# A change to a kernel

A Trainium2 kernel in Tile for eight cores. Each change is traced through the code before it is run; then its result is given, and at the end why.

## The reference

~~~python
import jax, jax.numpy as jnp
from jax import lax
import numpy as np
D_MODEL = 1024
BATCH = 1
SEQ = 512
DEPTH = 1
CHUNK = 64
PLE_DIM = 256
HEAD_DIM = 64
SWA_HEADS = 8
SWA_KV_HEADS = 2
SWA_GROUP = SWA_HEADS // SWA_KV_HEADS
WINDOW = 128
SWA_BLOCK = WINDOW
FOX_HEADS = 8
FOX_BLOCK = 128
D_FF = 4 * D_MODEL
N_BRANCH = 2
RMS_EPS = 1e-6
SWA_Q = SWA_HEADS * HEAD_DIM
SWA_KV = SWA_KV_HEADS * HEAD_DIM
FOX_W = FOX_HEADS * HEAD_DIM
GATE_W = N_BRANCH * D_MODEL
SPLIT_POINTS = tuple(np.cumsum([SWA_Q, SWA_KV, SWA_KV, FOX_W, FOX_W, FOX_W, FOX_HEADS]).tolist())
D_IN = SPLIT_POINTS[-1] + GATE_W
kernel_name = "hybrid_swa_sink_fox_gated_block"
def alibi_slopes(n_heads):
    return jnp.asarray(np.array([2.0 ** (-8.0 * (h + 1) / n_heads) for h in range(n_heads)], dtype=np.float32))
def rms_norm(x, g):
    x32 = x.astype(jnp.float32)
    y = x32 * lax.rsqrt(jnp.mean(jnp.square(x32), axis=-1, keepdims=True) + RMS_EPS)
    return (y * g.astype(jnp.float32)).astype(x.dtype)
def sliding_window_attention(q, k, v, sinks):
    B, S = q.shape[0], q.shape[1]
    nb = S // SWA_BLOCK
    SB = SWA_BLOCK
    qb = q.reshape(B, nb, SB, SWA_KV_HEADS, SWA_GROUP, HEAD_DIM)
    kb = k.reshape(B, nb, SB, SWA_KV_HEADS, HEAD_DIM)
    vb = v.reshape(B, nb, SB, SWA_KV_HEADS, HEAD_DIM)
    def band(t):
        prev = jnp.pad(t[:, :-1], ((0, 0), (1, 0), (0, 0), (0, 0), (0, 0)))
        return jnp.concatenate([prev, t], axis=2)
    k_band, v_band = band(kb), band(vb)
    s = jnp.einsum('bnqkgd,bnskd->bnkgqs', qb, k_band).astype(jnp.float32) * (HEAD_DIM ** -0.5)
    qi = jnp.arange(SB)[:, None] + SB
    si = jnp.arange(2 * SB)[None, :]
    chunk_diff = qi // CHUNK - si // CHUNK
    band_ok = (chunk_diff >= 0) & (chunk_diff <= WINDOW // CHUNK)
    real_key = (jnp.arange(nb)[:, None, None] > 0) | (si >= SB)[None]
    mask = band_ok[None] & real_key
    slopes = alibi_slopes(SWA_HEADS).reshape(SWA_KV_HEADS, SWA_GROUP)
    alibi = -slopes[:, :, None, None] * jnp.abs(qi - si).astype(jnp.float32)
    s = jnp.where(mask[None, :, None, None], s + alibi[None, None], -jnp.inf)
    sink = jnp.broadcast_to(sinks.astype(jnp.float32).reshape(SWA_KV_HEADS, SWA_GROUP)[None, None, :, :, None, None],
                            s.shape[:-1] + (1,))
    probs = jax.nn.softmax(jnp.concatenate([s, sink], axis=-1), axis=-1)[..., :-1]
    out = jnp.einsum('bnkgqs,bnskd->bnqkgd', probs.astype(v.dtype), v_band)
    return out.reshape(B, S, SWA_Q)
def forgetting_attention(q, k, v, f_logit):
    B, S = q.shape[0], q.shape[1]
    nb = S // FOX_BLOCK
    log_f = jax.nn.log_sigmoid(f_logit.astype(jnp.float32))
    c = jnp.cumsum(log_f, axis=1)
    c_k = c.transpose(0, 2, 1)
    kh = k.transpose(0, 2, 1, 3)
    vh = v.transpose(0, 2, 1, 3)
    q_blocks = q.reshape(B, nb, FOX_BLOCK, FOX_HEADS, HEAD_DIM).transpose(1, 0, 3, 2, 4)
    c_blocks = c.reshape(B, nb, FOX_BLOCK, FOX_HEADS).transpose(1, 0, 3, 2)
    k_pos = jnp.arange(S)
    scale = HEAD_DIM ** -0.5
    def one_block(args):
        qb, cq, n = args
        s = jnp.einsum('bhqd,bhsd->bhqs', qb, kh).astype(jnp.float32) * scale
        s = s + cq[..., None] - c_k[:, :, None, :]
        q_pos = n * FOX_BLOCK + jnp.arange(FOX_BLOCK)
        s = jnp.where((k_pos[None, :] <= q_pos[:, None])[None, None], s, -jnp.inf)
        probs = jax.nn.softmax(s, axis=-1)
        return jnp.einsum('bhqs,bhsd->bhqd', probs.astype(vh.dtype), vh)
    out = lax.map(one_block, (q_blocks, c_blocks, jnp.arange(nb, dtype=jnp.int32)))
    return out.transpose(1, 0, 3, 2, 4).reshape(B, S, FOX_W)
def setup_float32(seed: int = 0) -> dict:
    key = jax.random.key(0)
    ks = jax.random.split(key, 18)
    def dense(k, fan_in, fan_out):
        return jax.random.normal(k, (DEPTH, fan_in, fan_out), jnp.float32) * fan_in ** -0.5
    def gain(k, shape):
        return 1.0 + 0.02 * jax.random.normal(k, shape, jnp.float32)
    return {
        "x": jax.random.normal(ks[0], (BATCH, SEQ, D_MODEL), jnp.float32),
        "p": jax.random.normal(ks[1], (DEPTH, BATCH, SEQ, PLE_DIM), jnp.float32),
        "g_mix": gain(ks[2], (DEPTH, D_MODEL)),
        "w_in": dense(ks[3], D_MODEL, D_IN),
        "b_forget": 3.0 + 0.5 * jax.random.normal(ks[4], (DEPTH, FOX_HEADS), jnp.float32),
        "swa_sinks": 0.5 * jax.random.normal(ks[5], (DEPTH, SWA_HEADS), jnp.float32),
        "w_br_swa": dense(ks[6], SWA_Q, D_MODEL),
        "w_br_fox": dense(ks[7], FOX_W, D_MODEL),
        "w_mix_out": dense(ks[8], D_MODEL, D_MODEL),
        "g_mlp": gain(ks[9], (DEPTH, D_MODEL)),
        "w_ff1": dense(ks[10], D_MODEL, D_FF),
        "w_ff2": dense(ks[11], D_FF, D_MODEL),
        "g_ple": gain(ks[12], (DEPTH, D_MODEL)),
        "w_ple_gate": dense(ks[13], D_MODEL, D_MODEL),
        "w_ple_proj": dense(ks[14], PLE_DIM, D_MODEL),
        "g_final": gain(ks[15], (D_MODEL,)),
    }
def reference_float32(x, p, g_mix, w_in, b_forget, swa_sinks, w_br_swa, w_br_fox, w_mix_out,
              g_mlp, w_ff1, w_ff2, g_ple, w_ple_gate, w_ple_proj, g_final):
    B, S = x.shape[0], x.shape[1]
    h = x
    for i in range(DEPTH):
        u = rms_norm(h, g_mix[i])
        z = u @ w_in[i]
        q_a, k_a, v_a, q_b, k_b, v_b, f_b, gate_logits = jnp.split(z, SPLIT_POINTS, axis=-1)
        y_a = sliding_window_attention(
            q_a.reshape(B, S, SWA_HEADS, HEAD_DIM),
            k_a.reshape(B, S, SWA_KV_HEADS, HEAD_DIM),
            v_a.reshape(B, S, SWA_KV_HEADS, HEAD_DIM),
            swa_sinks[i]) @ w_br_swa[i]
        y_b = forgetting_attention(
            q_b.reshape(B, S, FOX_HEADS, HEAD_DIM),
            k_b.reshape(B, S, FOX_HEADS, HEAD_DIM),
            v_b.reshape(B, S, FOX_HEADS, HEAD_DIM),
            f_b + b_forget[i]) @ w_br_fox[i]
        gates = jax.nn.sigmoid(gate_logits).reshape(B, S, N_BRANCH, D_MODEL)
        mixed = gates[:, :, 0] * y_a + gates[:, :, 1] * y_b
        h = h + mixed @ w_mix_out[i]
        u = rms_norm(h, g_mlp[i])
        h = h + jnp.square(jax.nn.relu(u @ w_ff1[i])) @ w_ff2[i]
        ple_gate = jax.nn.sigmoid(rms_norm(h, g_ple[i]) @ w_ple_gate[i])
        h = h + ple_gate * (p[i] @ w_ple_proj[i])
    return rms_norm(h, g_final)
_drawn_inputs = setup_float32
def setup_float32(seed=0):
    import zlib
    import numpy as np
    out = dict(_drawn_inputs(seed))
    spreads = {}
    factors = {'g_mix': 7.913,
     'swa_sinks': 8.0,
     'g_mlp': 9.432,
     'g_ple': 200.0,
     'g_final': 23.847,
     'p': 8.0,
     'w_ple_gate': 8.0,
     'w_ple_proj': 8.0}
    for name, (base, spread) in spreads.items():
        noise = np.random.default_rng([zlib.crc32(name.encode()), seed]).standard_normal(out[name].shape)
        drawn = base * np.exp(spread * noise) if base else spread * noise
        out[name] = __import__('jax').numpy.asarray(drawn.astype(out[name].dtype))
    for name, factor in factors.items():
        out[name] = (out[name] * factor).astype(out[name].dtype)
    return out
def setup_inputs():
    return {k: jnp.asarray(v).astype(jnp.bfloat16) for k, v in setup_float32(0).items()}
def reference(**inputs):
    out = reference_float32(**{k: v.astype(jnp.float32) for k, v in inputs.items()})
    return jax.tree.map(lambda v: v.astype(jnp.bfloat16), out)
~~~

## The kernel

This version passes the check below.

~~~python
import concourse.bass as bass
from concourse import mybir
from concourse.libnrt import PhysicalAddress, get_dma_mask_from_physical, logical_to_physical_core_id
from concourse.masks import make_identity
BF = mybir.dt.bfloat16
F16 = mybir.dt.float16
F32 = mybir.dt.float32
AF = mybir.ActivationFunctionType
ALU = mybir.AluOpType
AX = mybir.AxisListType
ET = mybir.EngineType
ALL8 = ("core_a", "core_b", "hbm")
GROUPS = [list(range(8))]
EPS = 1e-6
NEG = -1e30
LNEXP = "natural_log_exp_and_others"
SIGM = "sigmoid_and_others"
def input_shard_spec():
    return {
        "p": (None, None, ALL8, None),
        "x": (None, ALL8, None),
        "b_forget": (None, ALL8),
        "swa_sinks": (None, ALL8),
        "w_ff1": (None, None, ALL8),
        "w_ff2": (None, ALL8, None),
    }
def kernel(tc, ins, outs):
    nc = tc.nc
    with (
        tc.sbuf_pool(name="sb", bufs=1) as sb,
        tc.sbuf_pool(name="wk", bufs=3) as wk,
        tc.psum_pool(name="ps", bufs=1) as pp,
        tc.manual_schedule(engines={ET.PE, ET.Activation, ET.DVE, ET.SP}),
    ):
        body(tc, nc, ins, outs[0], sb, wk, pp)
def body(tc, nc, ins, out, sb, wk, pp):
    V, S, G, T, D = nc.vector, nc.scalar, nc.gpsimd, nc.tensor, nc.sync
    def psA(name, dt=F32, shape=(128, 512)):
        return pp.tile(list(shape), dt, name=name, tag="A", bufs=4)
    def psB(name, dt=F32, shape=(128, 512)):
        return pp.tile(list(shape), dt, name=name, tag="B", bufs=2)
    def psC(name, dt=F32, shape=(128, 512)):
        return pp.tile(list(shape), dt, name=name, tag="C", bufs=2)
    def after(later, earlier):
        tc.add_manual_dep(later.ins, earlier.ins.name,
                          mybir.DependencyInfo(mybir.DependencyClass.Sync, mybir.DependencyReason.DATA),
                          reason="order of loads")
        return later
    S.preload_act_table_set(LNEXP)
    xo = sb.tile([64, 1024], BF, name="xo")
    S.dma_start(out=xo[:], in_=ins["x"][0])
    w_in = ins["w_in"][0].rearrange("(k p) n -> p k n", p=128)
    wf8 = sb.tile([128, 8, 8], BF, name="wf8")
    S.dma_start(out=wf8[:], in_=w_in[:, :, 2304:2312])
    graw = sb.tile([8, 4, 128], BF, name="graw")
    gnames = ("g_mix", "g_mlp", "g_ple", "g_final")
    def load_g(i):
        src = ins[gnames[i]][:] if i == 3 else ins[gnames[i]][0]
        return (S if i < 2 else D).dma_start(out=graw[:, i, :], in_=src.rearrange("(k p) -> k p", p=128))
    load_g(0)
    load_g(1)
    bfo = sb.tile([128, 1], BF, name="bfo")
    wbr = sb.tile([128, 8, 1024], BF, name="wbr", tag="big16")
    def load_br(h):
        D.dma_start(out=wbr[0:64, h:h + 2, :], in_=ins["w_br_swa"][0, h * 64:(h + 2) * 64].rearrange("(h d) n -> d h n", d=64))
        D.dma_start(out=wbr[64:128, h:h + 2, :], in_=ins["w_br_fox"][0, h * 64:(h + 2) * 64].rearrange("(h d) n -> d h n", d=64))
    pid = D.partition_id()
    QA, QB, KA, KB = (sb.tile([128, 512], F16, name=nm) for nm in ("QA", "QB", "KA", "KB"))
    sph = sb.tile([128, 4, 128], F16, name="sph")
    vz = sb.tile([128, 4, 3, 64], F16, name="vz")
    sinkc = sb.tile([128, 1], BF, name="sinkc")
    wq = sb.tile([128, 8, 128], BF, name="wq")
    wkk = sb.tile([128, 8, 128], BF, name="wkk")
    wv = sb.tile([128, 8, 128], BF, name="wv")
    wf = sb.tile([128, 8, 1], BF, name="wf")
    wg = sb.tile([128, 8, 256], BF, name="wg")
    kv = (pid // 4) * 64
    D.dma_start(out=wq[:, :, 0:64], in_=w_in[:, :, bass.ds(pid * 64, 64)])
    D.dma_start(out=wq[:, :, 64:128], in_=w_in[:, :, bass.ds(pid * 64 + 768, 64)])
    D.dma_start(out=wkk[:, :, 0:64], in_=w_in[:, :, bass.ds(kv + 512, 64)])
    D.dma_start(out=wkk[:, :, 64:128], in_=w_in[:, :, bass.ds(pid * 64 + 1280, 64)])
    zero = sb.tile([128, 512], BF, name="zero")
    V.memset(zero[:], 0.0)
    slopes = sb.tile([128, 8], F32, name="slopes")
    for h in range(8):
        V.memset(slopes[:, h:h + 1], 2.0 ** (-(h + 1)))
    islopes = sb.tile([128, 8], F32, name="islopes")
    for h in range(8):
        V.memset(islopes[:, h:h + 1], 2.0 ** (h + 1))
    pid_s = S.partition_id()
    myslope = sb.tile([128, 1], F32, name="myslope")
    onesb = sb.tile([128, 128], BF, name="onesb")
    V.memset(onesb[:], 1.0)
    eps = sb.tile([128, 1], F32, name="eps")
    V.memset(eps[:], EPS)
    ramp = sb.tile([128, 32], BF, name="ramp")
    V.tensor_tensor_scan(ramp[:], onesb[:, 0:32], zero[:, 0:32], 0.0, op0=ALU.add, op1=ALU.add)
    rampT = sb.tile([128, 32], BF, name="rampT")
    V.transpose(rampT[:], ramp[:])
    idb = sb.tile([128, 128], BF, name="idb")
    V.memset(idb[:], 0.0)
    for i in range(4):
        r = slice(32 * i, 32 * i + 32)
        V.tensor_tensor(idb[r, r], ramp[r, :], rampT[r, :], op=ALU.is_equal)
    def warm(n, w=512, ps=None):
        t = (ps or psB)("warm")
        for _ in range(n):
            T.matmul(t[:, 0:w], zero[:, 0:128], zero[:, 0:w], start=True, stop=True)
    warm(40, 64)
    xops = [psA("xops", BF, (128, 4, 64)) for _ in range(2)]
    for k in range(8):
        T.transpose(xops[k // 4][:, k % 4, :], xo[:, k * 128:(k + 1) * 128], idb[0:64, 0:64])
    gps = psC("gps", BF, (128, 4, 8))
    gT = sb.tile([128, 32], F32, name="gT")
    T.transpose(gps[:, 0, :], graw[:, 0, :], idb[0:8, 0:8])
    V.tensor_copy(gT[:, 0:8], gps[:, 0, :])
    def gB(i, k0, k1, w=64):
        return gT[:, 8 * i + k0:8 * i + k1].unsqueeze(2).to_broadcast([128, k1 - k0, w])
    def rstd_tail(sp, nm):
        ln = sb.tile([128, 64], F32, name="ln" + nm)
        S.activation(ln[:], sp[:], AF.Ln, bias=eps[:], scale=1.0 / 1024)
        r = sb.tile([128, 64], F32, name="r" + nm)
        S.activation(r[:], ln[:], AF.Exp, scale=-0.5)
        return r
    def stat_mm(sp, sq, k0, k1):
        for k in range(k0, k1):
            T.matmul(sp[:], onesb[:], sq[:, k, :], start=k == 0, stop=k == 7)
    H = ((0, 4), (4, 8))
    UA = ((0, 1), (1, 2), (2, 4), (4, 6), (6, 8))
    PIECES = ((0, 1), (1, 3), (3, 8))
    def norm_mul(nm, hg, r, pieces):
        u = []
        for i, (a, b) in enumerate(pieces):
            t = sb.tile([128, b - a, 64], F16, name=f"{nm}{i}")
            last = V.tensor_tensor(t[:], hg[:, a:b, :], r[:].unsqueeze(1).to_broadcast([128, b - a, 64]), op=ALU.mult)
            u.append(t)
        return u, last
    def gather_u(u, nm, tag, pieces):
        res = []
        for i, (a, b) in enumerate(pieces):
            t = sb.tile([128, b - a, 8, 64], F16, name=f"{nm}{i}", tag=f"{tag}{i}")
            with tc.collective(replica_groups=GROUPS, shared_outs=[t[:]], sems=1, stream=f"{nm}{i}") as cc:
                (recv,) = cc.sems
                inc = cc.remote_dma_broadcast_einops(t[:], u[i][:], remote_sem=recv, repeat="R p k f -> S p k R f")
                cc.wait_inc(recv, inc, acquire=[t[:]])
            res += [t[:, k] for k in range(b - a)]
        return res
    sq1 = sb.tile([128, 8, 64], BF, name="sq1")
    xg = sb.tile([128, 8, 64], F32, name="xg")
    ssp1 = psC("ssp1", F32, (128, 64))
    for i, (a, b) in enumerate(H):
        S.activation(sq1[:, a:b], xops[i][:], AF.Square)
        V.tensor_tensor(xg[:, a:b], xops[i][:], gB(0, a, b), op=ALU.mult)
        warm(1 if i else 3, 128)
        stat_mm(ssp1, sq1, a, b)
    r1 = rstd_tail(ssp1, "1")
    S.copy(myslope[:], slopes[:, bass.ds(pid_s, 1)])
    myislope = sb.tile([128, 1], F32, name="myislope")
    S.copy(myislope[:], islopes[:, bass.ds(pid_s, 1)])
    S.copy(wf[:], wf8[:, :, bass.ds(pid_s, 1)])
    xT = sb.tile([128, 8, 64], BF, name="xT")
    for i, (a, b) in enumerate(H):
        S.copy(xT[:, a:b], xops[i][:])
    u1, last_u1 = norm_mul("u1", xg, r1, UA)
    warm(18, 128)
    T.transpose(gps[:, 1, :], graw[:, 1, :], idb[0:8, 0:8])
    warm(2, 128)
    V.tensor_copy(gT[:, 8:16], gps[:, 1, :])
    ua = gather_u(u1, "ua", "ua", UA)
    def load_w(t, ap, k0, k1, dep=None, cs=slice(None)):
        r = ap.rearrange("(k p) n -> p k n", p=128)
        i = D.dma_start(out=t[:, k0:k1, cs], in_=r[:, k0:k1, cs])
        if dep is not None:
            after(i, dep)
    after(D.dma_start(out=bfo[:], in_=ins["b_forget"][:, :].to_broadcast([128, 1])), last_u1)
    (D.dma_start(out=wv[:, :, 0:64], in_=w_in[:, :, bass.ds(kv + 640, 64)]))
    D.dma_start(out=wv[:, :, 64:128], in_=w_in[:, :, bass.ds(pid * 64 + 1792, 64)])
    D.dma_start(out=sinkc[:], in_=ins["swa_sinks"][:, :].to_broadcast([128, 1]))
    for i in range(2):
        D.dma_start(out=wg[:, i * 4:i * 4 + 4, :], in_=w_in[:, i * 4:i * 4 + 4, bass.ds(pid * 256 + 2312, 256)])
    for i in range(2, 4):
        load_g(i)
    po = sb.tile([64, 256], BF, name="po")
    for h in range(0, 8, 2):
        load_br(h)
    wmix = sb.tile([128, 8, 1024], BF, name="wmix")
    for k in range(4):
        load_w(wmix, ins["w_mix_out"][0], k, k + 1)
    load_w(wmix, ins["w_mix_out"][0], 4, 5, cs=slice(0, 256))
    tri = sb.tile([128, 512], F16, name="tri")
    G.memset(tri[:], 1.0)
    G.affine_select(out=tri[:], in_=tri[:], compare_op=ALU.is_ge, fill=0.0, base=0,
                    pattern=[[1, 512]], channel_multiplier=-1)
    cmask = sb.tile([128, 128], BF, name="cmask")
    G.memset(cmask[:], 0.0)
    G.affine_select(out=cmask[:], in_=cmask[:], compare_op=ALU.is_ge, fill=NEG, base=0,
                    pattern=[[-1, 128]], channel_multiplier=1)
    dist = sb.tile([128, 256], F32, name="dist")
    G.iota(dist[:], [[-1, 256]], base=128, channel_multiplier=1, allow_small_or_imprecise_dtypes=True)
    idh = sb.tile([128, 128], F16, name="idh")
    V.tensor_copy(idh[:], idb[:])
    idq = sb.tile([128, 128], F16, name="idq")
    V.tensor_scalar(idq[:], idb[:], 1.0 / 256, None, op0=ALU.mult)
    dmask = sb.tile([128, 257], BF, name="dmask")
    V.scalar_tensor_tensor(dmask[:, 0:256], dist[:], -1.0, dist[:], op0=ALU.mult, op1=ALU.min)
    V.memset(dmask[0:64, 192:256], NEG)
    V.memset(dmask[64:128, 0:64], NEG)
    dslope = sb.tile([128, 128], BF, name="dslope")
    V.tensor_scalar(dslope[:], idb[:], myslope[:], None, op0=ALU.mult)
    losel = sb.tile([64, 1], F32, name="losel")
    V.memset(losel[:], 0.0)
    V.memset(losel[0:2, :], -1.0)
    V.memset(losel[0:1, :], 0.0)
    V.memset(sph[:], 0.0)
    G.memset(QB[0:64, :], 0.0)
    G.memset(QB[0:3, :], 1.0)
    G.memset(QA[64:128, :], 0.0)
    G.memset(KA[64:128, :], 0.0)
    G.memset(vz[:, :, 1, :], 0.0)
    LAND = ((1, 2), (2, 3), (3, 5), (5, 7), (7, 8))
    land = [sb.tile([64, b - a, 1024], BF, name=f"land{a}") for a, b in LAND]
    for t in land:
        G.memset(t[:], 0.0)
    qp = psA("qp")
    kp = psA("kp")
    def qk_mm(w, p, k0, k1):
        for k in range(k0, k1):
            T.matmul(p[:], w[:, k, :], ua[k], start=k == 0, stop=k == 7)
    def f_mm():
        for t in range(4):
            for k in range(8):
                T.matmul(fps[:, t:t + 1], ua[k][:, 2 * t:2 * t + 2, :], wf[:, k, :], start=k == 0, stop=k == 7)
    vps = {}
    def v_mm(i):
        p = psB("vps", F32, (128, 2, 128))
        for t in range(2):
            for k in range(8):
                T.matmul(p[:, t, :], ua[k][:, 4 * i + 2 * t:4 * i + 2 * t + 2, :], wv[:, k, :], start=k == 0, stop=k == 7)
        vps[i] = p
    def evac_half(eng, t, p, r, sc=1.0):
        r = slice(64 * r, 64 * r + 64)
        if eng is S:
            S.activation(t[r, :], p[r, :], AF.Copy, scale=sc)
        else:
            V.tensor_scalar(t[r, :], p[r, :], sc, None, op0=ALU.mult)
    fps = psC("fps", F32, (128, 4))
    lf, na, sp = (sb.tile([128, 4], F32, name=nm) for nm in ("lf", "na", "sp"))
    def sp_in():
        V.tensor_scalar(lf[:], fps[:], bfo[:], None, op0=ALU.add)
        V.scalar_tensor_tensor(na[:], lf[:], -1.0, lf[:], op0=ALU.mult, op1=ALU.min)
    def sp_act():
        S.activation(na[:], na[:], AF.Exp)
        S.activation(na[:], na[:], AF.Ln, bias=1.0)
    def sp_hi():
        V.scalar_tensor_tensor(sp[:], lf[:], 0.0, na[:], op0=ALU.min, op1=ALU.subtract)
        V.tensor_scalar(sph[:, :, 0:2], sp[:].unsqueeze(2).to_broadcast([128, 4, 2]), -1.0, None, op0=ALU.mult)
        V.scalar_tensor_tensor(sph[:, :, 2], sp[:], -1.0, sph[:, :, 0], op0=ALU.mult, op1=ALU.subtract)
    def v_out(eng, i):
        (S.copy if eng is S else V.tensor_copy)(vz[:, 2 * i:2 * i + 2, 0:3:2, :],
                                                vps[i][:].rearrange("p t (h d) -> p t h d", h=2))
    cps = psC("cps")
    chi = sb.tile([64, 512], F16, name="chi")
    def dec_mm():
        for t in range(4):
            T.matmul(cps[:, t * 128:512], sph[:, t, :], tri[:, 0:512 - t * 128], start=t == 0, stop=t == 3)
    def c_hi():
        S.copy(chi[:], cps[0:64, :])
    def c_lo():
        V.scalar_tensor_tensor(KB[0:64, :], chi[:], losel[:], cps[0:64, :], op0=ALU.mult, op1=ALU.add)
    oTs = []
    def oT_init(i):
        t = psC("oT")
        T.matmul(t[:, 256 * i:256 * i + 256], zero[:, 0:128], zero[:, 0:256], start=True, stop=False, skip_group_check=True)
        oTs.append(t)
    oS = sb.tile([128, 512], F16, name="oS")
    gsend = sb.tile([128, 2, 512], F16, name="gsend")
    class Unit:
        def __init__(self, half, n):
            self.half, self.n = half, n
            self.kb0 = (n - 1 if n else 0) if half == 0 else 0
            self.nk = n + 1 - self.kb0
            self.w = self.nk * 128
        def scores(self):
            qs = slice(self.n * 128, (self.n + 1) * 128)
            ks = slice(self.kb0 * 128, (self.n + 1) * 128)
            w = self.w
            s = self.s = psA("s")
            if self.half == 0:
                T.matmul(s[:, 0:w + 1], dslope[:], dmask[:, 256 - w:257], start=True, stop=False)
                T.matmul(s[:, 0:w], QA[:, qs], KA[:, ks], start=False, stop=True)
                self.we = w + 1
            else:
                T.matmul(s[:, 0:w], QB[:, qs], KB[:, ks], start=True, stop=False)
                T.matmul(s[:, w - 128:w], idb[:], cmask[:], start=False, stop=True)
                self.we = w
        def rmax(self):
            self.nm = wk.tile([128, 1], F32, name="nm", bufs=6)
            V.tensor_reduce(self.nm[:], self.s[:, 0:self.we], axis=AX.X, op=ALU.max, negate=True)
        def exp(self):
            self.P = wk.tile([128, 513], F16, name="P", bufs=6)
            self.rs = wk.tile([128, 1], F32, name="rs", bufs=6)
            S.activation(self.P[:, 0:self.we], self.s[:, 0:self.we], AF.Exp, bias=self.nm[:], accum_out=self.rs[:])
        def recip(self):
            self.rc = wk.tile([128, 1], F32, name="rc", bufs=8)
            V.reciprocal(self.rc[:], self.rs[:])
        def diag(self, eng):
            self.dr = wk.tile([128, 128], F16, name="dr", bufs=8)
            eng.tensor_scalar(self.dr[:], idh[:], self.rc[:], None, op0=ALU.mult)
        def trans(self):
            self.pt = psB("pt")
            for j in range(self.nk):
                T.matmul(self.pt[:, j * 128:(j + 1) * 128], self.P[:, j * 128:(j + 1) * 128], self.dr[:], start=True, stop=True)
        def evac(self, eng):
            self.PT = wk.tile([128, 512], F16, name="PT", bufs=8)
            (S.copy if eng is S else V.tensor_copy)(self.PT[:, 0:self.w], self.pt[:, 0:self.w])
        def pv(self):
            h, n = self.half, self.n
            for j in range(self.nk):
                T.matmul(oTs[n // 2][:, n * 128:(n + 1) * 128], vz[:, self.kb0 + j, h:h + 2, :],
                         self.PT[:, j * 128:(j + 1) * 128], start=False, stop=False, skip_group_check=True)
    gall = sb.tile([128, 2, 8, 64], F16, name="gall")
    def gate_act(b, gp):
        r = S.activation(gsend[:, b, :], gp[:], AF.Sigmoid)
        dst = gall[:, b]
        with tc.collective(replica_groups=GROUPS, shared_outs=[dst], sems=1, stream=f"g{b}") as cc:
            (recv,) = cc.sems
            inc = cc.remote_dma_broadcast_einops(dst, gsend[:, b, :], remote_sem=recv, rearrange="R p (S f) -> S p R f")
            cc.wait_inc(recv, inc, acquire=[dst])
        return r
    A = [Unit(0, n) for n in range(4)]
    B = [Unit(1, n) for n in range(4)]
    oT_init(0)
    gp = [None, None]
    def gate_part(b, k0, k1):
        if gp[b] is None:
            gp[b] = psA("gp")
        for k in range(k0, k1):
            T.matmul(gp[b][:], wg[:, k, b * 128:(b + 1) * 128], ua[k], start=k == 0, stop=k == 7)
    qk_mm(wq, qp, 0, 1)
    qk_mm(wkk, kp, 0, 1)
    qk_mm(wq, qp, 1, 2)
    qk_mm(wkk, kp, 1, 2)
    qk_mm(wq, qp, 2, 4)
    qk_mm(wkk, kp, 2, 4)
    qk_mm(wkk, kp, 4, 6)
    qk_mm(wq, qp, 4, 6)
    f_mm()
    qk_mm(wq, qp, 6, 8)
    sp_in()
    qk_mm(wkk, kp, 6, 8)
    sp_act()
    evac_half(S, QB, qp, 1, 0.125)
    v_mm(0)
    sp_hi()
    V.tensor_scalar(dmask[:, 256:257], sinkc[:], myislope[:], None, op0=ALU.mult)
    evac_half(S, KA, kp, 0)
    evac_half(S, QA, qp, 0, 0.125)
    dec_mm()
    v_out(V, 0)
    evac_half(S, KB, kp, 1)
    A[0].scores()
    A[3].scores()
    c_hi()
    A[0].rmax()
    A[2].scores()
    A[3].rmax()
    A[1].scores()
    A[0].exp()
    v_mm(1)
    c_lo()
    A[3].exp()
    A[2].rmax()
    B[1].scores()
    A[3].recip()
    A[1].rmax()
    A[2].exp()
    B[3].scores()
    A[3].diag(G)
    v_out(V, 1)
    oT_init(1)
    A[1].exp()
    B[1].rmax()
    gate_part(1, 0, 2)
    A[2].recip()
    B[3].rmax()
    B[1].exp()
    A[2].diag(G)
    A[3].trans()
    B[2].scores()
    A[3].evac(S)
    gate_part(1, 2, 4)
    A[1].recip()
    B[1].recip()
    B[2].rmax()
    B[3].exp()
    A[1].diag(G)
    A[2].trans()
    gate_part(0, 0, 2)
    A[0].recip()
    B[1].diag(V)
    A[0].diag(G)
    B[2].exp()
    A[2].evac(V)
    B[1].trans()
    B[0].scores()
    B[3].recip()
    A[1].trans()
    B[1].evac(S)
    B[3].diag(G)
    gate_part(1, 4, 6)
    B[0].rmax()
    A[1].evac(S)
    B[2].recip()
    B[2].diag(V)
    B[0].exp()
    A[0].trans()
    B[1].pv()
    B[3].trans()
    A[0].evac(S)
    B[0].recip()
    A[2].pv()
    S.preload_act_table_set(SIGM)
    A[1].pv()
    B[3].evac(V)
    B[0].diag(G)
    B[2].trans()
    gate_part(1, 6, 8)
    B[2].evac(V)
    B[0].trans()
    B[3].pv()
    B[0].evac(V)
    A[3].pv()
    B[2].pv()
    last_g = gate_act(1, gp[1])
    B[0].pv()
    A[0].pv()
    gate_part(0, 2, 4)
    last_o = V.tensor_copy(oS[:, 256:512], oTs[1][:, 256:512])
    last_o = S.copy(oS[:, 0:256], oTs[0][:, 0:256])
    oall = sb.tile([128, 8, 64], F16, name="oall")
    with tc.collective(replica_groups=GROUPS, shared_outs=[oall[:]], sems=1, stream="o") as cc:
        (recv,) = cc.sems
        inc = cc.remote_dma_broadcast_einops(oall[:], oS[:], remote_sem=recv, rearrange="R p (S f) -> S p R f")
        cc.wait_inc(recv, inc, acquire=[oall[:]])
    gate_part(0, 4, 6)
    gate_part(0, 6, 8)
    last_g = gate_act(0, gp[0])
    S.preload_act_table_set(LNEXP)
    load_w(wmix, ins["w_mix_out"][0], 4, 6, last_o, slice(256, 1024))
    load_w(wmix, ins["w_mix_out"][0], 6, 7, last_g)
    load_w(wmix, ins["w_mix_out"][0], 5, 6, cs=slice(0, 256))
    load_w(wmix, ins["w_mix_out"][0], 7, 8)
    D.dma_start(out=po[:], in_=ins["p"][0, 0])
    HM = ((0, 2), (2, 5), (5, 8))
    mp = []
    def mp_init(i):
        a, b = HM[i]
        p = (psA if i == 2 else psB)("mp", F32, (128, b - a, 64))
        T.matmul(p[:], idb[:], xT[:, a:b, :], start=True, stop=False, skip_group_check=True)
        mp.append(p)
    mp_init(0)
    t1 = sb.tile([128, 8, 64], F16, name="t1")
    t2 = sb.tile([128, 8, 64], F16, name="t2")
    mixed = sb.tile([128, 8, 64], F16, name="mixed")
    for a, b in H:
        ya = psA("ya", F32, (128, 4, 64))
        yb = psA("yb", F32, (128, 4, 64))
        for m in range(a, b):
            ms = slice(m * 128, (m + 1) * 128)
            for h in range(8):
                T.matmul(ya[:, m - a, :], wbr[0:64, h, ms], oall[0:64, h, :], start=h == 0, stop=h == 7)
                T.matmul(yb[:, m - a, :], wbr[64:128, h, ms], oall[64:128, h, :], start=h == 0, stop=h == 7)
        def by_core(t):
            return t.rearrange("p (r b) f -> p r b f", b=2)
        gv = gall[:].rearrange("p b r f -> p r b f")
        for e in (slice(1, 2), slice(0, 1)) if a == 0 else (slice(0, 2),):
            for t, y, c in ((t1, ya, 0), (t2, yb, 4)):
                V.tensor_tensor(by_core(t[:, a:b])[:, :, e], by_core(y[:])[:, :, e],
                                gv[:, c + a // 2:c + b // 2, e], op=ALU.mult)
        V.tensor_tensor(mixed[:, a:b], t1[:, a:b], t2[:, a:b], op=ALU.add)
    mp_init(1)
    mp_init(2)
    def proj64(p, w, src, k0, k1, m0=0, m1=8):
        for m in range(m0, m1):
            for k in range(k0, k1):
                T.matmul(p[:, m - m0, :], w[:, k, m * 128:(m + 1) * 128], src[:, k, :], start=k == k0, stop=k == k1 - 1)
    w1 = sb.tile([128, 8, 512], BF, name="w1")
    for k in range(0, 8, 2):
        load_w(w1, ins["w_ff1"][0], k, k + 2, last_g if k == 0 else None)
    def mix_mm(i, k0, k1):
        a, b = HM[i]
        for m in range(a, b):
            for k in range(k0, k1):
                T.matmul(mp[i][:, m - a, :], wmix[:, k, m * 128:(m + 1) * 128], mixed[:, k, :], start=False, stop=False,
                         skip_group_check=True)
    h1 = sb.tile([128, 8, 64], F16, name="h1")
    hg1 = sb.tile([128, 8, 64], F32, name="hg1")
    sq2 = sb.tile([128, 8, 64], BF, name="sq2")
    ssp2 = psC("ssp2", F32, (128, 64))
    for k0, k1 in ((0, 4), (4, 6), (6, 7), (7, 8)):
        for i in (1, 2, 0) if k0 == 4 else range(3):
            mix_mm(i, k0, k1)
    pops = psC("pops", BF, (128, 2, 72))
    for i in range(2):
        T.transpose(pops[:, i, 64:72], graw[:, 2 + i, :], idb[0:8, 0:8])
    for k in range(2):
        T.transpose(pops[:, k, 0:64], po[:, k * 128:(k + 1) * 128], idb[0:64, 0:64])
    a, b = HM[0]
    V.tensor_copy(h1[:, a:b], mp[0][:])
    V.tensor_tensor(sq2[:, a:b], h1[:, a:b], h1[:, a:b], op=ALU.mult)
    for i in (1, 2):
        a, b = HM[i]
        S.activation(sq2[:, a:b], mp[i][:], AF.Square)
    for i in range(3):
        a, b = HM[i]
        V.tensor_tensor(hg1[:, a:b], mp[i][:], gB(1, a, b), op=ALU.mult)
    feats = [k for i in (1, 0, 2) for k in range(*HM[i])]
    warm(1, 128, ps=psA)
    for k in feats:
        T.matmul(ssp2[:], onesb[:], sq2[:, k, :], start=k == feats[0], stop=k == feats[-1])
    warm(8, ps=psA)
    r2 = rstd_tail(ssp2, "2")
    u2, last_u2 = norm_mul("u2", hg1, r2, PIECES)
    for i in (1, 2):
        a, b = HM[i]
        S.copy(h1[:, a:b], mp[i][:])
    V.tensor_copy(gT[:, 16:32].rearrange("p (i k) -> p i k", i=2), pops[:, :, 64:72])
    poT = sb.tile([128, 2, 64], BF, name="poT")
    V.tensor_copy(poT[:], pops[:, :, 0:64])
    ub = gather_u(u2, "ub", "ub", PIECES)
    w2 = sb.tile([128, 4, 1024], BF, name="w2")
    for k in range(4):
        load_w(w2, ins["w_ff2"][0], k, k + 1, last_u2 if k == 0 else None)
    wproj = sb.tile([128, 2, 1024], BF, name="wproj")
    load_w(wproj, ins["w_ple_proj"][0], 0, 2)
    wple = sb.tile([128, 8, 1024], BF, name="wple", tag="big16")
    for k in range(8):
        load_w(wple, ins["w_ple_gate"][0], k, k + 1)
    aT = sb.tile([128, 4, 512], F16, name="aT")
    fp = [psA("fp") for _ in range(4)]
    for k0, k1 in PIECES[:-1]:
        for m in range(4):
            for k in range(k0, k1):
                T.matmul(fp[m][:], w1[:, k, m * 128:(m + 1) * 128], ub[k], start=k == 0, stop=False)
    for m in range(4):
        for k in range(PIECES[-1][0], 8):
            T.matmul(fp[m][:], w1[:, k, m * 128:(m + 1) * 128], ub[k], start=False, stop=k == 7)
        rl = wk.tile([128, 512], F16, name="rl")
        S.activation(rl[:], fp[m][:], AF.Relu, scale=1.0 / 16)
        V.tensor_tensor(aT[:, m, :], rl[:], rl[:], op=ALU.mult)
    CH = [(0, 2), (2, 4), (4, 6), (6, 7), (7, 8)]
    recvs = []
    h2 = sb.tile([128, 8, 64], F16, name="h2")
    hg2 = sb.tile([128, 8, 64], F32, name="hg2")
    sq3 = sb.tile([128, 8, 64], BF, name="sq3")
    ssp3 = psC("ssp3", F32, (128, 64))
    def ff2_mm(dp, m, k0, k1, t0=0, t1=512):
        for k in range(k0, k1):
            T.matmul(dp[:], w2[:, k, m * 128:(m + 1) * 128], aT[:, k, t0:t1], start=k == 0, stop=k == 3)
    def ff2_chunk(c):
        a, b = CH[c]
        n = b - a
        ds_ = wk.tile([128, n, 512], F16, name=f"ds{n}", bufs=3 if n == 2 else 2)
        if c == 4:
            for f, t0, t1 in ((V.tensor_copy, 0, 256), (V.tensor_copy, 256, 384), (S.copy, 384, 512)):
                dp = psA("dp", F32, (128, t1 - t0))
                ff2_mm(dp, a, 0, 4, t0, t1)
                f(ds_[:, 0, t0:t1], dp[:])
        elif c == 0:
            dps = [psA("dp") for _ in range(2)]
            for k0, k1 in ((0, 3), (3, 4)):
                for m in range(2):
                    ff2_mm(dps[m], m, k0, k1)
            V.tensor_copy(ds_[:, 0, :], dps[0][:])
            S.copy(ds_[:, 1, :], dps[1][:])
        else:
            for m in range(a, b):
                dp = psA("dp")
                ff2_mm(dp, m, 0, 4)
                if m % 2 or m == 6:
                    S.copy(ds_[:, m - a, :], dp[:])
                else:
                    V.tensor_copy(ds_[:, m - a, :], dp[:])
        dr_ = wk.tile([128, 8, n, 64], F16, name=f"drr{n}", bufs=3 if n == 2 else 2)
        with tc.collective(replica_groups=GROUPS, shared_outs=[dr_[:]], sems=1, stream=f"d{c}") as cc:
            (recv,) = cc.sems
            inc = cc.remote_dma_broadcast_einops(dr_[:], ds_[:], remote_sem=recv, rearrange="R p m (S f) -> S p R m f")
            cc.wait_inc(recv, inc, acquire=[dr_[:]])
        recvs.append(dr_)
    def sum_chunk_dve(c):
        a, b = CH[c]
        src = recvs[c]
        n = 8
        while n > 2:
            n //= 2
            t = wk.tile([128, n, b - a, 64], F16, name=f"tree{n}", bufs=1)
            V.tensor_tensor(t[:], src[:, 0:n], src[:, n:2 * n], op=ALU.add)
            src = t
        s1 = wk.tile([128, b - a, 64], F32, name="tree1", bufs=1)
        V.tensor_tensor(s1[:], src[:, 0], src[:, 1], op=ALU.add)
        V.scalar_tensor_tensor(h2[:, a:b, :], s1[:], 256.0, h1[:, a:b, :], op0=ALU.mult, op1=ALU.add)
        S.activation(sq3[:, a:b], h2[:, a:b], AF.Square)
    def sum_chunk(c):
        a, b = CH[c]
        sp2 = psB("sp2", F32, (128, b - a, 64))
        if c == 4:
            T.matmul(sp2[:], idq[:], h1[:, a:b, :], start=True, stop=False)
        for r in range(8):
            T.matmul(sp2[:], idh[:], recvs[c][:, r, :, :], start=r == 0 and c < 4, stop=r == 7)
        if c == 4:
            S.activation(sq3[:, a:b], sp2[:], AF.Square, scale=256.0)
            V.tensor_scalar(h2[:, a:b, :], sp2[:], 256.0, None, op0=ALU.mult)
            return
        V.scalar_tensor_tensor(h2[:, a:b, :], sp2[:], 256.0, h1[:, a:b, :], op0=ALU.mult, op1=ALU.add)
        S.activation(sq3[:, a:b], h2[:, a:b], AF.Square)
    for c in range(5):
        ff2_chunk(c)
        if c == 2:
            sum_chunk_dve(0)
    for c in range(1, 4):
        sum_chunk(c)
    V.tensor_tensor(hg2[:, 0:4], h2[:, 0:4], gB(2, 0, 4), op=ALU.mult)
    sum_chunk(4)
    V.tensor_tensor(hg2[:, 4:8], h2[:, 4:8], gB(2, 4, 8), op=ALU.mult)
    stat_mm(ssp3, sq3, 0, 7)
    warm(1)
    stat_mm(ssp3, sq3, 7, 8)
    pjp = psC("pjp", F32, (128, 8, 64))
    for m in range(8):
        for k in range(2):
            T.matmul(pjp[:, m, :], wproj[:, k, m * 128:(m + 1) * 128], poT[:, k, :], start=k == 0, stop=k == 1)
    pj = sb.tile([128, 8, 64], F16, name="pj")
    warm(2)
    r3 = rstd_tail(ssp3, "3")
    S.preload_act_table_set(SIGM)
    u3 = sb.tile([128, 8, 64], F16, name="u3")
    for a, b in ((0, 2), (2, 4), (4, 8)):
        V.tensor_tensor(u3[:, a:b], hg2[:, a:b], r3[:].unsqueeze(1).to_broadcast([128, b - a, 64]), op=ALU.mult)
    V.tensor_copy(pj[:], pjp[:])
    th3 = sb.tile([128, 8, 64], F16, name="th3")
    ad = sb.tile([128, 8, 64], F16, name="ad")
    h3 = sb.tile([128, 8, 64], F16, name="h3")
    hg3 = sb.tile([128, 8, 64], BF, name="hg3")
    sq4 = sb.tile([128, 8, 64], BF, name="sq4")
    ssp4 = psC("ssp4", F32, (64, 1))
    PARTS = ((0, 3), (3, 6), (6, 8))
    lps = []
    for a, b in PARTS:
        lp = psA("lp", F32, (128, b - a, 64))
        if a == 0:
            T.matmul(lp[:], zero[:, 0:128], zero[:, 0:(b - a) * 64], start=True, stop=False, skip_group_check=True)
            for k in range(8):
                for m in range(a, b):
                    T.matmul(lp[:, m - a, :], wple[:, k, m * 128:(m + 1) * 128], u3[:, k, :], start=False, stop=False,
                             skip_group_check=True)
        else:
            proj64(lp, wple, u3, 0, 8, a, b)
        lps.append(lp)
    KS = 5
    ops = [psB("op", BF, (64, KS * 128)), psB("op", BF, (64, (8 - KS) * 128))]
    def th(i):
        a, b = PARTS[i]
        S.activation(th3[:, a:b], lps[i][:], AF.Sigmoid)
    def ad_(i):
        a, b = PARTS[i]
        V.tensor_tensor(ad[:, a:b], th3[:, a:b], pj[:, a:b], op=ALU.mult)
    def h3_(i):
        a, b = PARTS[i]
        V.tensor_tensor(h3[:, a:b], ad[:, a:b], h2[:, a:b], op=ALU.add)
    def hg_(eng, i):
        a, b = PARTS[i]
        eng.tensor_tensor(hg3[:, a:b], h3[:, a:b], gB(3, a, b), op=ALU.mult)
    def sq_(eng, i):
        a, b = PARTS[i]
        if eng is S:
            S.activation(sq4[:, a:b], h3[:, a:b], AF.Square)
        else:
            eng.tensor_tensor(sq4[:, a:b], h3[:, a:b], h3[:, a:b], op=ALU.mult)
    th(0)
    ad_(0)
    h3_(0)
    th(1)
    hg_(G, 0)
    sq_(S, 0)
    ad_(1)
    th(2)
    h3_(1)
    S.preload_act_table_set(LNEXP)
    hg_(G, 1)
    ad_(2)
    sq_(V, 1)
    h3_(2)
    sq_(V, 2)
    hg_(V, 2)
    def op_(k):
        t, o = ops[k // KS], k % KS * 128
        T.transpose(t[:, o:o + 128], hg3[:, k, :], idb[:])
    for a, b in ((0, 3), (3, 8)):
        for k in range(a, b):
            T.matmul(ssp4[:], sq4[:, k, :], onesb[:, 0:1], start=k == 0, stop=k == 7)
        if a == 0:
            warm(1)
        for k in range(a, b):
            op_(k)
    r4 = sb.tile([64, 1], F32, name="r4")
    ln4 = sb.tile([64, 1], F32, name="ln4")
    S.activation(ln4[:], ssp4[:], AF.Ln, bias=eps[0:64], scale=1.0 / 1024)
    S.activation(r4[:], ln4[:], AF.Exp, scale=-0.5)
    ob = sb.tile([64, 1024], BF, name="ob")
    S.activation(ob[:, KS * 128:], ops[1][:], AF.Copy, scale=r4[:])
    V.tensor_scalar(ob[:, 0:KS * 128], ops[0][:], r4[:], None, op0=ALU.mult)
    D.dma_start(out=out[0, 0:64], in_=ob[:])
    with tc.collective(replica_groups=GROUPS, shared_outs=[t[:] for t in land], sems=5, stream="z") as cc:
        for arm in tc.SwitchCoreId([ET.Pool], n=256):
            rank = arm.logical % 8
            def phys(r):
                return logical_to_physical_core_id(arm.logical - rank + r, arm.node_id_4)
            to = PhysicalAddress.from_phys(phys(0), node_id=arm.node_id_4)
            for i, (a, b) in enumerate(LAND):
                if a <= rank < b:
                    cc.remote_dma(land[i][:, rank - a, :], ob[:], remote_sem=cc.sems[i], pid=to.pnc, routing_id=to.rid,
                                  dma_engine_mask=get_dma_mask_from_physical(arm.pa.phys, to.phys))
            if rank == 0:
                cc.wait_entry_barrier(synchronizes=[t[:] for t in land])
                for i, (a, b) in enumerate(LAND):
                    n = sum(get_dma_mask_from_physical(phys(r), to.phys).bit_count() for r in range(a, b))
                    cc.wait_inc(cc.sems[i], n, acquire=[land[i][:]])
    for i, (a, b) in enumerate(LAND):
        (D if i % 2 else S).dma_start(out=out[0, a * 64:b * 64].rearrange("(r p) f -> p r f", p=64), in_=land[i][:])
~~~

## The check

Each version is built for the chip and then run in the instruction-level simulator with its race detector on. The run must end, and the outputs must be finite and agree with the reference within bounds. A version can fail by a data race, a semaphore race, a deadlock, NaN or inf, wrong values, a read of memory that it has not written, or a refusal by the build. The simulator fills memory that was never written with NaN and refuses most reads of bytes that still belong to an earlier tile. Tile gives a tile its slot at its first write; tiles of one tag take their slots in the order in which the code first writes them, while other ready work may be reordered; a deadlock over slots is found when the kernel is built.

## Change 1, to the kernel above

~~~diff
--- before.py
+++ after.py
@@ -551,7 +551,7 @@
     CH = [(0, 2), (2, 4), (4, 6), (6, 7), (7, 8)]
     recvs = []
     h2 = sb.tile([128, 8, 64], F16, name="h2")
-    hg2 = sb.tile([128, 8, 64], F32, name="hg2")
+    hg2 = sb.tile([128, 8, 64], F16, name="hg2")
     sq3 = sb.tile([128, 8, 64], BF, name="sq3")
     ssp3 = psC("ssp3", F32, (128, 64))
     def ff2_mm(dp, m, k0, k1, t0=0, t1=512):
@@ -608,6 +608,7 @@
         for r in range(8):
             T.matmul(sp2[:], idh[:], recvs[c][:, r, :, :], start=r == 0 and c < 4, stop=r == 7)
         if c == 4:
+            V.scalar_tensor_tensor(hg2[:, a:b], sp2[:], 4.0, gB(2, a, b), op0=ALU.mult, op1=ALU.mult)
             S.activation(sq3[:, a:b], sp2[:], AF.Square, scale=256.0)
             V.tensor_scalar(h2[:, a:b, :], sp2[:], 256.0, None, op0=ALU.mult)
             return
@@ -617,50 +618,53 @@
         ff2_chunk(c)
         if c == 2:
             sum_chunk_dve(0)
-    for c in range(1, 4):
-        sum_chunk(c)
-    V.tensor_tensor(hg2[:, 0:4], h2[:, 0:4], gB(2, 0, 4), op=ALU.mult)
-    sum_chunk(4)
-    V.tensor_tensor(hg2[:, 4:8], h2[:, 4:8], gB(2, 4, 8), op=ALU.mult)
-    stat_mm(ssp3, sq3, 0, 7)
-    warm(1)
-    stat_mm(ssp3, sq3, 7, 8)
     pjp = psC("pjp", F32, (128, 8, 64))
     for m in range(8):
         for k in range(2):
             T.matmul(pjp[:, m, :], wproj[:, k, m * 128:(m + 1) * 128], poT[:, k, :], start=k == 0, stop=k == 1)
     pj = sb.tile([128, 8, 64], F16, name="pj")
-    warm(2)
+    S.copy(pj[:], pjp[:])
+    PARTS = ((0, 3), (3, 6), (6, 8))
+    lps = []
+    for a, b in PARTS:
+        lp = psA("lp", F32, (128, b - a, 64))
+        T.matmul(lp[:], zero[:, 0:128], zero[:, 0:(b - a) * 64], start=True, stop=False, skip_group_check=True)
+        lps.append(lp)
+    def lp_mm(i, k0, k1):
+        a, b = PARTS[i]
+        for k in range(k0, k1):
+            for m in range(a, b):
+                T.matmul(lps[i][:, m - a, :], wple[:, k, m * 128:(m + 1) * 128], hg2[:, k, :], start=False, stop=False,
+                         skip_group_check=True)
+    def hg2_(a, b):
+        V.scalar_tensor_tensor(hg2[:, a:b], h2[:, a:b], 1.0 / 64, gB(2, a, b), op0=ALU.mult, op1=ALU.mult)
+    sum_chunk(1)
+    hg2_(0, 4)
+    sum_chunk(2)
+    sum_chunk(3)
+    hg2_(4, 7)
+    lp_mm(0, 0, 4)
+    sum_chunk(4)
+    lp_mm(1, 0, 4)
+    stat_mm(ssp3, sq3, 0, 8)
+    lp_mm(2, 0, 4)
+    for i in range(3):
+        lp_mm(i, 4, 8)
     r3 = rstd_tail(ssp3, "3")
     S.preload_act_table_set(SIGM)
-    u3 = sb.tile([128, 8, 64], F16, name="u3")
-    for a, b in ((0, 2), (2, 4), (4, 8)):
-        V.tensor_tensor(u3[:, a:b], hg2[:, a:b], r3[:].unsqueeze(1).to_broadcast([128, b - a, 64]), op=ALU.mult)
-    V.tensor_copy(pj[:], pjp[:])
+    zg = sb.tile([128, 8, 64], F32, name="zg")
     th3 = sb.tile([128, 8, 64], F16, name="th3")
     ad = sb.tile([128, 8, 64], F16, name="ad")
     h3 = sb.tile([128, 8, 64], F16, name="h3")
     hg3 = sb.tile([128, 8, 64], BF, name="hg3")
     sq4 = sb.tile([128, 8, 64], BF, name="sq4")
     ssp4 = psC("ssp4", F32, (64, 1))
-    PARTS = ((0, 3), (3, 6), (6, 8))
-    lps = []
-    for a, b in PARTS:
-        lp = psA("lp", F32, (128, b - a, 64))
-        if a == 0:
-            T.matmul(lp[:], zero[:, 0:128], zero[:, 0:(b - a) * 64], start=True, stop=False, skip_group_check=True)
-            for k in range(8):
-                for m in range(a, b):
-                    T.matmul(lp[:, m - a, :], wple[:, k, m * 128:(m + 1) * 128], u3[:, k, :], start=False, stop=False,
-                             skip_group_check=True)
-        else:
-            proj64(lp, wple, u3, 0, 8, a, b)
-        lps.append(lp)
     KS = 5
     ops = [psB("op", BF, (64, KS * 128)), psB("op", BF, (64, (8 - KS) * 128))]
     def th(i):
         a, b = PARTS[i]
-        S.activation(th3[:, a:b], lps[i][:], AF.Sigmoid)
+        V.scalar_tensor_tensor(zg[:, a:b], lps[i][:], 64.0, r3[:].unsqueeze(1).to_broadcast([128, b - a, 64]), op0=ALU.mult, op1=ALU.mult)
+        S.activation(th3[:, a:b], zg[:, a:b], AF.Sigmoid)
     def ad_(i):
         a, b = PARTS[i]
         V.tensor_tensor(ad[:, a:b], th3[:, a:b], pj[:, a:b], op=ALU.mult)
@@ -677,13 +681,13 @@
         else:
             eng.tensor_tensor(sq4[:, a:b], h3[:, a:b], h3[:, a:b], op=ALU.mult)
     th(0)
+    th(1)
     ad_(0)
     h3_(0)
-    th(1)
+    th(2)
     hg_(G, 0)
     sq_(S, 0)
     ad_(1)
-    th(2)
     h3_(1)
     S.preload_act_table_set(LNEXP)
     hg_(G, 1)
~~~

### Trace

1. The diff by hunk:
   - `hg2` goes from F32 to F16, [128,8,64] in SBUF.
   - `sum_chunk`, c == 4: a new V op reads `sp2` (tag B) and `gB(2,7,8)`, and writes `hg2[:, 7:8]`.
   - `pjp` (tag C) moves ahead of the chunk sums. `pj` is now copied by S instead of V. Three `lp` tiles (tag A) are zeroed early, and `lp_mm` feeds `hg2` directly to TensorE. `hg2_` writes slices 0:4 and 4:7 scaled by 1/64. `warm(1)` and `warm(2)` go, and `stat_mm(ssp3, …)` becomes one call.
   - `u3` goes and `zg` (F32) comes. `th` becomes a V product into `zg` followed by Sigmoid from `zg`.
   - The order of `th(1)` and `th(2)` among the tail ops changes.

2. Algebra. Before: logits = Σ wple·(h2·g·r3). After: `hg2` = h2·g/64, `lp` = Σ wple·hg2, and `zg` = lp·64·r3. r3 depends only on the token column f (`r3` is [128,64], broadcast over k), so it factors out of the sum over features. For chunk 4, `sp2` holds h2/256 because `idq` is 1/256 and c4 starts with `idq`·h1; multiplying by 4.0 gives h2/64. Both scales agree.

3. Does F16 overflow? The `g_mlp` factor 9.4 makes the ff1 pre-activations about 9.4 in spread. The squared relu has an rms near 108, so h2 is roughly 110 in spread and perhaps 600 at its extremes. g_ple is near 200, so `hg2` is about 340 in spread and about 2000 at the extremes, against 65504. `lp` is F32 in PSUM at a few thousand. `zg` is around 1600 in spread, the same logits as before. The rounding of the moving operand is one F16 rounding, as `u3` had. No inf arises and precision is not visibly worse.

4. Who writes `hg2` before each read? `CH` is (0,2),(2,4),(4,6),(6,7),(7,8). `sum_chunk_dve(0)` writes `h2[:,0:2]` and `sum_chunk(1)` writes 2:4; then `hg2_(0,4)` reads 0:4. `sum_chunk(2)` and `sum_chunk(3)` write 4:6 and 6:7, then `hg2_(4,7)`. Slice 7 comes from the new line inside `sum_chunk(4)`. `lp_mm(i,0,4)` reads slices 0..3 and `lp_mm(i,4,8)` reads 4..7, all after their writers in program order, so Tile tracks each as a RAW dependence. Nothing is unwritten.

5. `sq3` for `stat_mm(ssp3, sq3, 0, 8)`: 0:2 comes from the DVE chunk's Square, 2:7 from chunks 1 to 3, and 7:8 from the c4 Square; all are traced earlier. The start falls at k=0 and the stop at k=7, both in one call.

6. Tag C, two slots. First writes now run … `pops`, `ssp2`, `pjp`, `ssp3`, `ssp4`. `ssp3` is created earlier but gets its slot at `stat_mm`, after `pjp`. Does `pjp` find a slot? `pops` is freed by the `gT` and `poT` copies and `ssp2` by its Ln, all in queues ahead of ff2. `ssp3` takes the other slot. `ssp4` waits for `pjp`, which `S.copy(pj[:], pjp[:])` releases, or for `ssp3`, released by Ln. Neither waits on `ssp4`, so no cycle.

7. Tag A, four slots. The first writes are `fp`×4, then dp: 2+2+2+1+3 = 10, then `lp`×3. At the first `lp` zeroing, the most that can be live are the c3 dp and the three c4 dps. Their readers are S.copy for m=6, then V, V, S for c4, all earlier in the V and S queues than any reader of `lp`. On V, `sum_chunk_dve(0)` sits ahead of the c4 copies and waits for chunk 0's receive; that send needs only dps copied earlier. S runs the chunk-0 Square, then the c3/c4 copies, then `pj`; `pj` waits for `pjp`, issued by PE before the `lp` zeros. No cycle. Three `lp` tiles fit with one slot spare, and no later tile uses tag A.

8. Tag B, two slots: `sp2` for c=1..4, then `warm`, `op`, `op`. The `sp2` of c=3 needs that of c=1, freed by its V op. The c=4 tile needs c=2's, freed likewise. The removed `warm` calls only took slots; nothing read what they wrote. In the tail, `warm` takes a slot, `ops[0]` the other, and `ops[1]` the warm slot, which has only PE writes.

9. Could queue order cross? PE: `sum_chunk(1..3)`, `lp_mm(0,0,4)`, c4 sums, `lp_mm(1,0,4)`, stat, the rest. V: c1, `hg2_(0,4)`, c2, c3, `hg2_(4,7)`, then the c4 ops. PE at `lp_mm(0,0,4)` waits on V's `hg2_(0,4)`, which needs only c1. V's c4 ops wait on PE beyond that. PE's stat waits on S's c4 Square, which waits on `sp2`. The chain only moves forward.

10. PSUM state of `lp`. The zeroing matmul with start=True covers all (b-a)·64 columns: 192, 192 and 128 fp32, at most 768 bytes in its own bank. Later matmuls have start=False, so by the Trainium skill's page on PSUM they add where the bits are set, which the zeroing did. No other start hits that bank, since each tile pads to a bank. `pjp` fills one bank (8·64·4 = 2048 bytes), and each m finishes k=0,1 before the next start clears bits, so finished sums keep their data.

11. Bank conflict on `sp2` for c4: V, then S, then V read one bank. The S and V reads would collide in hardware if simultaneous, but they touch one tile, whose same-bank accesses by two engines Tile serializes. V's read of `lps[0]` meets PE writing `lps[1]` or `lps[2]` only in other banks.

12. Operands. The new V ops have one PSUM input at most: `sp2` with `gB` from SBUF, and `lps[i]` with `r3` from SBUF. `hg2_` has two SBUF inputs, both starting at partition 0. Shapes: `hg2[:,7:8]`, `sp2` and `gB` are [128,1,64]; `zg`, `lps` and the `r3` broadcast are [128,3,64] or [128,2,64]. A BF `wple` with an F16 moving operand is the pairing `u3` used. G touches only SBUF.

13. The tail. V: zg0, zg1, ad0, h3_0, zg2, ad1, h3_1, ad2, … S: sig0, sig1, sig2, Square of h3 part 0, preload. ad0 waits on sig0, sig2 on zg2, and zg2 on `lp_mm(2,4,8)`. The S Square waits on h3_0, ahead of zg2 on V. No cycle. Sigmoid follows the SIGM preload; `pj` is copied under the earlier set, and copy is in every set.

14. Space: `u3` -1024, `hg2` -1024, `zg` +2048 bytes per partition. Net zero.

15. The riskiest new access is `lp_mm` reading `hg2` slice 7 and summing into early-zeroed banks. It is closed by the new V line in `sum_chunk(4)` and by the start=True zero matmul. The first-write order of tag C was the other risk, closed by `S.copy(pj[:], pjp[:])`. No fault was found; a pass is forecast.

Verdict before the run: it passes the check (chance of passing: 91 in 100).

### Result

The version passed the check.

## Why change 1 passed

A near version produced NaN or inf:

~~~text
concourse.bass_interp.WorkerFailure: Worker process crashed during simulation: 1 (exit code 1), 2 (exit code 1), 3 (exit code 1), 4 (exit code 1), 6 (exit code 1), 7 (exit code 1)
Worker 1 raised bass_rust.NonfiniteError: hg2_1052 has 18 nonfinite elements, 0.2197265625%
(The other workers' errors are in this exception's `raised`, and on stderr.)
~~~

From that version to this one:

~~~diff
--- before.py
+++ after.py
@@ -609,5 +609,5 @@
             T.matmul(sp2[:], idh[:], recvs[c][:, r, :, :], start=r == 0 and c < 4, stop=r == 7)
         if c == 4:
-            V.scalar_tensor_tensor(hg2[:, a:b], sp2[:], 256.0, gB(2, a, b), op0=ALU.mult, op1=ALU.mult)
+            V.scalar_tensor_tensor(hg2[:, a:b], sp2[:], 4.0, gB(2, a, b), op0=ALU.mult, op1=ALU.mult)
             S.activation(sq3[:, a:b], sp2[:], AF.Square, scale=256.0)
             V.tensor_scalar(h2[:, a:b, :], sp2[:], 256.0, None, op0=ALU.mult)
@@ -638,5 +638,5 @@
                          skip_group_check=True)
     def hg2_(a, b):
-        V.tensor_tensor(hg2[:, a:b], h2[:, a:b], gB(2, a, b), op=ALU.mult)
+        V.scalar_tensor_tensor(hg2[:, a:b], h2[:, a:b], 1.0 / 64, gB(2, a, b), op0=ALU.mult, op1=ALU.mult)
     sum_chunk(1)
     hg2_(0, 4)
@@ -664,5 +664,5 @@
     def th(i):
         a, b = PARTS[i]
-        V.tensor_tensor(zg[:, a:b], lps[i][:], r3[:].unsqueeze(1).to_broadcast([128, b - a, 64]), op=ALU.mult)
+        V.scalar_tensor_tensor(zg[:, a:b], lps[i][:], 64.0, r3[:].unsqueeze(1).to_broadcast([128, b - a, 64]), op0=ALU.mult, op1=ALU.mult)
         S.activation(th3[:, a:b], zg[:, a:b], AF.Sigmoid)
     def ad_(i):
~~~

The place where this could most easily have broken is the range of `hg2`. The change makes it F16 and multiplies `h2` by the gain before the division by the root mean square, so the product must stay under 65504, the largest F16 value. By estimate, `h2` has a spread near 110 (9.432² · √1.5 ≈ 109 after ff1). The `g_ple` factor is 200. Unscaled, the product has a spread near 22000 and overflows once `h2` passes about 327, roughly three spreads.

The near version wrote that unscaled product: `sp2[:], 256.0` for feature slice 7, and a plain `V.tensor_tensor` in `hg2_`. Its run ended with `hg2_1052 has 18 nonfinite elements, 0.2197265625%`. That share makes 8192 elements, which is 128 · 64, one feature slice. It is near the fraction expected beyond three spreads. The message does not say which instruction held the slice: likely a matmul's moving operand.

This version scales by `1.0 / 64`. For slice 7, `sp2` holds h2/256, and 4.0 gives the same h2/64. The spread falls to about 340. `th` restores the factor with `64.0`, on F32 PSUM into the F32 `zg`, where range is no concern. Moving `r3` after the matmul is exact algebra, because it depends only on the token column.

On a chip. No chip run of this version is shown, and a pass in the simulator leaves that open.

The trace in hindsight. The forecast was right, and step 3 decided it together with step 2: the scales agree, and 2000 at the extremes is far under 65504. The near version's message supports that estimate, since the same product without the 1/64 overflowed.

Step 9 is false where it says `hg2_(0,4)` "needs only c1". It reads `h2[:, 0:4]`, so it also needs `h2[:, 0:2]` from `sum_chunk_dve(0)`. That work stands earlier on V, so no cycle follows.

Step 15 named `lp_mm` on slice 7 and the order of tag C as the main risks and left out the range closed in step 3. The result also settles the tag C order for the build. No step rested on left-out lines.

To carry over. When a normalisation factor is moved past a matmul and the unnormalised product is stored in F16, estimate its extremes against 65504, and check that every writer carries the same scale and that the reader undoes it.
